# A change to a kernel

A Trainium2 kernel in Tile. Each change is traced through the code before it is run; then its result is given, and at the end why.

## The inputs

From the reference program:

~~~python
D_MODEL = 1024
BATCH = 1
SEQ = 1024
DEPTH = 2
HEAD_DIM = 64
N_HEADS = D_MODEL // HEAD_DIM
HEADS_A = 3 * N_HEADS // 8
HEADS_B = N_HEADS // 4
KV_HEADS_B = HEADS_B // 2
HEADS_C = N_HEADS - HEADS_A - HEADS_B
DILATED_PAIRS = ((128, 1), (512, 4), (2048, 16))
WINDOW_B = 128
MLSTM_CHUNK = 64
CONV_WIDTH = 5
FORGET_BIAS_LO = 3.0
FORGET_BIAS_HI = 6.0
N_BUCKETS = 32
REL_MAX_DIST = 1024
D_FF = -(-8 * D_MODEL // (3 * 256)) * 256
PLE_DIM = 256
EPS = 1e-6
NEG = -1e30
COL_SIZES = (HEADS_A * HEAD_DIM,) * 3 + (HEADS_B * HEAD_DIM, KV_HEADS_B * HEAD_DIM, KV_HEADS_B * HEAD_DIM) + (HEADS_C * HEAD_DIM,) * 4 + (4 * HEADS_C,)
D_IN = sum(COL_SIZES)
kernel_name = "hybrid_dilated_swa_mlstm_encoder"
_drawn_inputs = setup_inputs
def setup_inputs(seed: int = 0) -> dict:
    key = jax.random.key(seed)
    ks = jax.random.split(key, 16)
    f32 = jnp.float32
    def nrm(k, shape, s):
        return jax.random.normal(k, shape, f32) * s
    fb = jnp.linspace(FORGET_BIAS_LO, FORGET_BIAS_HI, HEADS_C, dtype=f32)
    zb = jnp.zeros((HEADS_C,), f32)
    return {
        'x': nrm(ks[0], (BATCH, SEQ, D_MODEL), 1.0),
        'p': nrm(ks[1], (DEPTH, BATCH, SEQ, PLE_DIM), 1.0),
        'rel_bias': nrm(ks[2], (N_BUCKETS, HEADS_A + HEADS_B), 0.2),
        'attn_norm': 1.0 + nrm(ks[3], (DEPTH, D_MODEL), 0.05),
        'w_in': nrm(ks[4], (DEPTH, D_MODEL, D_IN), D_MODEL ** -0.5),
        'qk_conv': nrm(ks[5], (DEPTH, CONV_WIDTH, 2 * HEADS_C * HEAD_DIM), CONV_WIDTH ** -0.5),
        'gate_bias': jnp.concatenate([zb, fb, zb, fb])[None] + nrm(ks[6], (DEPTH, 4 * HEADS_C), 0.1),
        'sink_logits': nrm(ks[7], (DEPTH, HEADS_B), 0.5),
        'mlstm_norm': 1.0 + nrm(ks[8], (DEPTH, HEADS_C * HEAD_DIM), 0.05),
        'w_out': nrm(ks[9], (DEPTH, D_MODEL, D_MODEL), D_MODEL ** -0.5),
        'ffn_norm': 1.0 + nrm(ks[10], (DEPTH, D_MODEL), 0.05),
        'w_up': nrm(ks[11], (DEPTH, D_MODEL, 2 * D_FF), D_MODEL ** -0.5),
        'w_down': nrm(ks[12], (DEPTH, D_FF, D_MODEL), D_FF ** -0.5),
        'ple_proj': nrm(ks[13], (DEPTH, PLE_DIM, D_MODEL), PLE_DIM ** -0.5),
        'ple_gate': nrm(ks[14], (DEPTH, D_MODEL, D_MODEL), D_MODEL ** -0.5),
        'final_norm': 1.0 + nrm(ks[15], (D_MODEL,), 0.05),
    }
def setup_inputs(seed=0):
    import zlib
    import numpy as np
    out = dict(_drawn_inputs(seed))
    spreads = {}
    factors = {'sink_logits': 64.0, 'rel_bias': 2.682}
    for name, (base, spread) in spreads.items():
        noise = np.random.default_rng([zlib.crc32(name.encode()), seed]).standard_normal(out[name].shape)
        drawn = base * np.exp(spread * noise) if base else spread * noise
        out[name] = __import__('jax').numpy.asarray(drawn.astype(out[name].dtype))
    for name, factor in factors.items():
        out[name] = (out[name] * factor).astype(out[name].dtype)
    return out
~~~

## The kernel

This version passes the check below. Parts that the changes do not touch are left out, as marked.

~~~python
import math
from contextlib import ExitStack
import numpy as np
import concourse.bass as bass
import concourse.tile as tile
from concourse import bacc as _bacc
from concourse import mybir
from concourse._compat import with_exitstack
from concourse.bass_utils import run_bass_kernel_spmd
from concourse.masks import make_identity
F32 = mybir.dt.float32
F32R = mybir.dt.float32r
AF = mybir.ActivationFunctionType
OP = mybir.AluOpType
AX = mybir.AxisListType
PSUM = bass.MemoryType.PSUM
DRAM = bass.MemoryType.DRAM
P = 128
S = 1024
D = 1024
DEPTH = 2
HD = 64
HA, HB, HC = 6, 4, 6
DFF = 2816
NFF = DFF // P
PLE = 256
NB = 32
EPS = 1e-6
NEG = -1e30
KT = D // P
NCH = S // P
GROUPS = ((64, 1, 1), (64, 4, 1), (128, 8, 2), (128, 1, 1))
FFN_CHUNKS = (8, 6, 6, 2)
NHEAD = 2
NLATE = 2
NIN = 26
def ap_of(base, dims, offset):
    return bass.AP(base.tensor, base.offset + offset, dims)
def mix(*streams):
    live = [[0.0, i, g, rate] for i, (g, rate) in enumerate(streams)]
    now = 0.0
    while live:
        for s in sorted(live, key=lambda e: e[:2]):
            try:
                cost = next(s[2])
            except StopIteration:
                live.remove(s)
                break
            if cost is not None:
                now = max(now, s[0])
                s[0] += cost * s[3]
                break
            s[0] = max(s[0], now)
        else:
            raise RuntimeError("every stream waits for another")
def drain(g):
    for _ in g:
        pass
class Trunk:
    def __init__(self, ctx, tc, t):
        self.tc, self.nc, self.t = tc, tc.nc, t
        self.pinned = False
        ent = ctx.enter_context
        self.const = ent(tc.tile_pool(name="const", bufs=1))
        self.big = ent(tc.tile_pool(name="big", bufs=16))
        self.rhs = ent(tc.tile_pool(name="rhs", bufs=32))
        self.sm = ent(tc.tile_pool(name="sm", bufs=2))
        self.ps = ent(tc.tile_pool(name="ps", bufs=1, space=PSUM))
        self.dram = ent(tc.tile_pool(name="dram", bufs=1, space=DRAM))
        self.att = None
        self.n = 0
        self.jobs = []
        self.njob = 0
        self.idma = 0
        self.isplit = 0
        self.wslot = self.slot
        self.beside = False
        self.weng = None
        self.spare = []
        self.ahead = 2
        self.raw = {}
        self.hl = {}
    def nm(self, s):
        self.n += 1
        return f"{s}{self.n}"
    def slot(self, s, dt=F32):
        return self.big.tile([P, S], dt, tag="s4", name=self.nm(s))
    def aslot(self, s, dt=F32):
        return self.att.tile([P, S], dt, tag="a4", name=self.nm(s), bufs=7)
    def half(self, s, dt=F32):
        return self.sm.tile([P, 512], dt, tag="s2", name=self.nm(s), bufs=10)
    def bank(self, s, tag="a"):
        return self.ps.tile([P, 512], F32, tag=tag, name=self.nm(s), bufs=6 if tag == "a" else 2)
    def pairs(self, n, s, pool=None):
        pool = pool or self.rhs
        return [[tuple(pool.tile([P, 512], F32R, tag="hl", name=self.nm(s)) for _ in range(2)) for _ in range(2)]
                for _ in range(n)]
    def split(self, pair, src, cs=slice(0, 512), eng=None):
        nc = self.nc
        hi, lo = pair
        self.pin(nc.scalar.copy(hi[:, cs], src))
        self.pin((eng or nc.vector).tensor_tensor(lo[:, cs], src, hi.bitcast(F32)[:, cs], OP.subtract))
    def pin(self, ins):
        if self.pinned:
            self.tc.keep_in_program_order(ins)
    def plan(self, shape, *srcs):
        self.jobs.append((shape, srcs))
    def load(self, j):
        nc = self.nc
        while self.idma < len(self.jobs):
            shape, srcs = self.jobs[self.idma]
            if self.idma > j + (self.ahead if len(srcs) == 1 else 1):
                break
            n = math.prod(shape)
            ws = []
            for src in srcs:
                w = self.slot("wr")
                dst = w[:, :n]
                if len(shape) == 2:
                    dst = dst.rearrange("p (f c) -> p f c", f=shape[0])
                nc.sync.dma_start(dst, src)
                ws.append(w)
            self.raw[self.idma] = ws, n
            self.idma += 1
    def fetch(self, j, further=1):
        self.load(j)
        while self.isplit < len(self.jobs) and self.isplit <= j + further:
            if len(self.jobs[self.isplit][1]) > 1:
                break
            (w,), n = self.raw.pop(self.isplit)
            hl = self.wslot("wh", F32R), self.wslot("wl", F32R)
            self.split(hl, w[:, :n], slice(0, n), self.weng)
            self.hl[self.isplit] = hl
            self.isplit += 1
    def factors(self, j, skip=0):
        nc = self.nc
        self.load(j)
        (a, b), _ = self.raw.pop(j)
        self.isplit = j + 1
        ops = self.hl[j] = []
        lo, hi = slice(0, 512), slice(512, 1024)
        def put(src):
            w = self.slot("wf", F32R)
            ops.append((w[:, lo], w[:, hi]))
            self.split(ops[-1], src)
        for cs in (lo, hi)[skip:]:
            put(a[:, cs])
            yield
        s1, s2 = (self.fs.tile([P, 512], F32, tag="s", name=self.nm("s")) for _ in range(2))
        nc.gpsimd.tensor_tensor(s1, b[:, lo], b[:, hi], OP.add)
        nc.gpsimd.tensor_tensor(s2, s1, a[:, lo], OP.subtract)
        put(s2)
        yield
        put(s1)
        yield
        nc.gpsimd.tensor_tensor(s2, a[:, hi], s2, OP.subtract)
        put(s2)
        yield
        nc.gpsimd.tensor_tensor(s1, a[:, lo], b[:, lo], OP.subtract)
        put(s1)
        yield
        put(b[:, hi])
    def take(self, further=1):
        j = self.njob
        self.njob += 1
        self.fetch(j, further)
        return self.hl.pop(j)
    def product(self, hl, rhs, hf, ps, c0=0):
        nc = self.nc
        hi, lo = hl
        n = len(rhs)
        for k, r in enumerate(rhs):
            rh, rl = r[hf]
            ks = slice(c0 + k * P, c0 + k * P + P)
            nc.tensor.matmul(ps, hi[:, ks], rh, start=k == 0, stop=False)
            nc.tensor.matmul(ps, hi[:, ks], rl, start=False, stop=False)
            nc.tensor.matmul(ps, lo[:, ks], rh, start=False, stop=k == n - 1)
            if k < n - 1:
                yield 650.0
    def dense(self, rhs, halves, *evacs, after=None, tag="d"):
        hls = [self.take(int(e is evacs[-1] and len(evacs) == 1)) for e in evacs]
        for hf in halves:
            for i, evac in enumerate(evacs):
                ps = self.bank("pd", tag)
                yield from self.product(hls[i], rhs, hf, ps)
                if after is not None:
                    after()
                    after = None
                evac(hf, slice(hf * 512, hf * 512 + 512), ps)
                yield 650.0
    def setup(self):
        nc, t, c = self.nc, self.t, self.const
        self.ident = c.tile([P, P], F32, name="ident")
        make_identity(nc, self.ident)
        one = self.half("one")[:, 0:P]
        nc.vector.memset(one, 1.0)
        self.ones = c.tile([P, P], F32R, name="ones")
        nc.vector.tensor_copy(self.ones, one)
        self.eps = c.tile([P, 1], F32, name="eps")
        nc.vector.memset(self.eps, EPS)
    def settings(self):
        nc, t, c = self.nc, self.t, self.const
        self.convw = c.tile([P, DEPTH, 6, 5], F32, name="convw")
        nc.sync.dma_start(self.convw, t["convw"])
        self.mnorm = c.tile([P, DEPTH, 3], F32, name="mnorm")
        nc.sync.dma_start(self.mnorm, t["mnorm"])
        nc.vector.tensor_scalar(self.mnorm, self.mnorm, 0.5, None, OP.mult)
        self.gbias = c.tile([64, DEPTH, 2], F32, name="gbias")
        nc.sync.dma_start(self.gbias, t["gbias"])
        self.sink = c.tile([P, DEPTH * HB], F32, name="sink")
        nc.sync.dma_start(self.sink, ap_of(t["sink"], [[0, P], [1, DEPTH * HB]], 0))
        self.nsink = c.tile([P, DEPTH * HB], F32, name="nsink")
        nc.vector.tensor_scalar(self.nsink, self.sink, -1.0, None, OP.mult)
    def tables(self):
        nc, t = self.nc, self.t
        n = 4 * (HA + HB)
        self.vecd = self.dram.tile([4, HA + HB, 512], F32, name="vecd")
        self.vrep = self.dram.tile([4, HA + HB, P, 512], F32, name="vrep")
        rb, oh, mk, rbr, ohr = (self.rhs.tile([P, 512], dt, tag="hl", name=self.nm("tb")) for dt in (F32, F32, F32, F32R, F32R))
        nc.sync.dma_start(oh, t["onehot"])
        nc.gpsimd.memset(rb[:, :n], 0.0)
        for g in range(4):
            nc.sync.dma_start(rb[g * NB : g * NB + NB, g * (HA + HB) : (g + 1) * (HA + HB)], t["rel_bias"])
        nc.sync.dma_start(mk[:n], t["bandmask"])
        nc.gpsimd.tensor_copy(ohr, oh)
        nc.vector.tensor_copy(rbr[:, :n], rb[:, :n])
        nc.vector.tensor_tensor(rbr[:, n : 2 * n], rb[:, :n], rbr[:, :n].bitcast(F32), OP.subtract)
        ps = self.bank("pv")
        for i in range(2):
            nc.tensor.matmul(ps[:n], rbr[:, i * n : i * n + n], ohr, start=i == 0, stop=i == 1)
        nc.vector.tensor_tensor(mk[:n], ps[:n], mk[:n], OP.add)
        nc.sync.dma_start(self.vecd.rearrange("g h c -> (g h) c"), mk[:n])
    def copies(self):
        nc = self.nc
        for g in range(4):
            h0, nh = (HA, HB) if g == 3 else (0, HA)
            nc.sync.dma_start(self.vrep[g, h0 : h0 + nh], ap_of(self.vecd, [[512, nh], [0, P], [1, 512]], (g * (HA + HB) + h0) * 512))
    def scratch(self):
        self.xd = self.dram.tile([KT, P, S], F32, name="xd")
        self.ud = self.dram.tile([3, S, HA * 66], F32, name="ud")
        self.yd = self.dram.tile([S, (HA + HC) * HD], F32, name="yd")
        self.sgd = self.dram.tile([3, P, S], F32, name="sgd")
        self.gd = self.dram.tile([NFF, P, S], F32, name="gd")
        self.md = self.dram.tile([64, S], F32, name="md")
        self.ad = self.dram.tile([64, NCH], F32, name="ad")
    def toeplitz(self, dst, g, h0, nh, width, shift, rows):
        src = ap_of(self.vrep, [[511, rows], [P * 512, nh], [1, width]], (g * (HA + HB) + h0) * P * 512 + shift)
        self.nc.sync.dma_start(dst, src)
    def squares(self, acc, xs, k):
        nc = self.nc
        a = acc[k % 2]
        if k < 2:
            nc.scalar.activation(a, xs, AF.Square)
        else:
            sq = self.half("sq")
            nc.scalar.activation(sq, xs, AF.Square)
            (nc.gpsimd if k in (2, 4) else nc.vector).tensor_tensor(a, a, sq, OP.add)
    def rsqrt(self, r, v, t, scale):
        nc = self.nc
        nc.scalar.activation(r, v, AF.Ln, scale=scale, bias=self.eps)
        nc.vector.tensor_scalar(t, v, -0.5 * scale, -0.5 * EPS, OP.mult, OP.add)
        nc.scalar.activation(r, r, AF.Exp, scale=-0.5)
        nc.vector.tensor_tensor(t, t, r, OP.mult)
        nc.vector.tensor_tensor(t, t, r, OP.mult)
        nc.vector.scalar_tensor_tensor(r, t, 1.5, r, OP.add, OP.mult)
    def logs(self):
        self.tc.keep_in_program_order(self.nc.scalar.preload_act_table_set("natural_log_exp_and_others"))
    def rstd(self, acc):
        nc = self.nc
        ps = self.bank("pn")
        for i, a in enumerate(acc):
            hl = self.half("ah", F32R), self.half("al", F32R)
            self.split(hl, a)
            nc.tensor.matmul(ps, self.ones, hl[0], start=i == 0, stop=False)
            nc.tensor.matmul(ps, self.ones, hl[1], start=False, stop=i == 1)
        r, t = self.half("rs"), self.half("rt")
        self.rsqrt(r, ps, t, 1.0 / D)
        return r
    def normalise(self, x, gi, acc, h, hf):
        return lambda: self.normed(x, gi, self.rstd(acc), h, hf)
    def normed(self, x, gi, r, h, hf):
        nc = self.nc
        cs = slice(hf * 512, hf * 512 + 512)
        for k in range(KT):
            y = self.half("ny")
            h[k][hf] = tuple(self.rhs.tile([P, 512], F32R, tag="hl", name=self.nm("h")) for _ in range(2))
            hi, lo = h[k][hf]
            nc.vector.scalar_tensor_tensor(y, x[k][:, cs], self.g[:, gi, k : k + 1], r, OP.mult, OP.mult)
            nc.scalar.copy(hi, y)
            if k % 2:
                nc.gpsimd.tensor_tensor(lo, y, hi.bitcast(F32), OP.subtract)
            else:
                nc.vector.tensor_tensor(lo, y, hi.bitcast(F32), OP.subtract)
    def ev_copy(self, dst, scale=None):
        nc = self.nc
        def f(hf, cs, ps):
            if self.r and self.beside:
                nc.scalar.copy(dst[:, cs], ps)
                nc.gpsimd.tensor_tensor(dst[:, cs], dst[:, cs], self.r[hf], OP.mult)
            elif self.r:
                nc.vector.scalar_tensor_tensor(dst[:, cs], ps, scale or 1.0, self.r[hf], OP.mult, OP.mult)
            elif scale is None:
                nc.scalar.copy(dst[:, cs], ps)
            else:
                nc.scalar.activation(dst[:, cs], ps, AF.Copy, scale=scale)
        return f
    def ev_parts(self, n, tls):
        def f(hf, cs, ps):
            s = 0.125 if n == "q" else 1.0
            if self.r:
                y = self.spare.pop() if self.spare else self.half("qk")
                self.nc.vector.scalar_tensor_tensor(y, ps, s, self.r[hf], OP.mult, OP.mult)
                ps, s = y, 1.0
            self.parts(n, tls, cs, ps, s)
        return f
# ... lines 316 to 329 left out
    def tokens(self, tl, g, T):
        if g == 0:
            return tl[:, T * P : T * P + P]
        if g == 1:
            return tl.rearrange("p (n r) -> p r n", r=4)[:, T // 2, (T % 2) * P : (T % 2) * P + P]
        return tl.rearrange("p (n r) -> p r n", r=8)[:, T, :]
    def values(self, vt, g, dst):
        nc = self.nc
        for i in range(2):
            ps = self.bank("pvt")
            for j in range(4):
                nc.tensor.transpose(ps[:, j * P : j * P + P], self.tokens(vt, g, 4 * i + j), self.ident)
            src = ps.rearrange("p (t h d) -> p t h d", t=4, h=2)
            if i:
                nc.scalar.copy(dst[:, 4:8, :, 0:64], src)
            else:
                nc.vector.tensor_copy(dst[:, 0:4, :, 0:64], src)
    def pipe(self, units, stages, lag):
        n = len(units)
        for i in range(n + lag[-1]):
            for s in range(len(stages) - 1, -1, -1):
                u = i - lag[s]
                if 0 <= u < n:
                    r = stages[s](units[u])
                    while r is None:
                        yield None
                        r = stages[s](units[u])
                    yield r
    def group_a(self, z):
# ... lines 359 to 361 left out
        def begin(p):
            va = self.att.tile([P, 3, NCH, 2, 65], F32, tag="va", name=self.nm("va"), bufs=2)
            nc.gpsimd.memset(va[:, :, :, :, 64:65], 1.0)
            vt = z.pop(("v", p))
            for g in range(3):
                self.values(vt, g, va[:, g])
            del vt
            b0, b1 = self.aslot("b"), self.aslot("b")
            self.toeplitz(b0[:, 0:512].rearrange("p (h w) -> p h w", h=2), 0, 2 * p, 2, 256, 191, P)
            bw = b0[:, 512:768].rearrange("p (h w) -> p h w", h=2)
# ... lines 372 to 374 left out
            self.toeplitz(b1[:, :768].rearrange("p (h w) -> p h w", h=2), 1, 2 * p, 2, 384, 127, P)
            st["b", p], st["v", p] = (b0, b1), va
        def bias(p, g, T, e):
            b0, b1 = st["b", p]
            if g == 0:
                return b0[:, 512 + e * P : 640 + e * P] if T == 7 else b0[:, e * 256 : e * 256 + 256]
            if g == 1:
                o = e * 384 + (0 if T % 2 else P)
                return b1[:, o : o + 256]
            return b0[:, 768 + e * P : 896 + e * P]
        def score(u):
            p, g, T = u
            cost = 0.0
            if g == 0 and T == 0:
                if ("k", p) not in z:
                    return None
# ... lines 391 to 393 left out
            us = self.sm.tile([P, 2, 66], F32, tag="us", name=self.nm("us"), bufs=6)
            wide = P if g == 2 or (g == 0 and T == 7) else 256
            pss = [self.bank("psc") for _ in range(2)]
            for i in range(2):
                for e in range(2):
# ... lines 399 to 401 left out
                    fl = dict(start=i == 0, stop=i == 1)
                    if g == 0 and T == 7:
                        nc.tensor.matmul(o[0:64], qt[:, 960:1024], kt[:, 896:1024], **fl)
                        nc.tensor.matmul(o[64:128], qt[:, 0:64].bitcast(F32), kt[:, 0:128].bitcast(F32), **fl)
# ... lines 406 to 418 left out
            st[u] = (pr, wide, us)
            if g == 2 and T == NCH - 1:
                z.pop(("q", p)), z.pop(("k", p)), st.pop(("b", p))
            return cost + 3.4 * wide
        def flip(u):
            pr, wide, us = st[u]
            pt = self.bank("ppt")
            n = 2 * wide
            for b in range(n // P):
                nc.tensor.transpose(pt[:, b * P : b * P + P], pr[:, b * P : b * P + P], self.ident)
            pT = self.half("pT")
            nc.scalar.copy(pT[:, :wide], pt[:, :wide])
            nc.vector.tensor_copy(pT[:, wide:n], pt[:, wide:n])
            st[u] = (pT, wide, us)
            return 109.0 * (n // P)
        def weigh(u):
            p, g, T = u
            pT, wide, us = st.pop(u)
            va = st["v", p][:, g]
            po = self.bank("po")
            for e in range(2):
                o = po[:, e * 65 : e * 65 + 65]
                w0 = e * wide
                if g == 0 and T == 7:
                    nc.tensor.matmul(o[0:64], pT[:, w0 : w0 + 64], va[:, 7, e, :], start=True, stop=True)
                    nc.tensor.matmul(o[64:128], pT[:, w0 + 64 : w0 + 128], va[:, 0, e, :], start=True, stop=True)
                elif g == 2:
                    nc.tensor.matmul(o, pT[:, w0 : w0 + P], va[:, T, e, :], start=True, stop=True)
                else:
                    t0 = T if g == 0 else (T // 2) * 2
                    nc.tensor.matmul(o, pT[:, w0 : w0 + P], va[:, t0, e, :], start=True, stop=False)
                    nc.tensor.matmul(o, pT[:, w0 + P : w0 + 256], va[:, t0 + 1, e, :], start=False, stop=True)
            nc.vector.tensor_copy(us[:, :, 0:65], po[:, :130].rearrange("p (e d) -> p e d", e=2))
            flat = us.rearrange("p e d -> p (e d)")
            ud = self.ud[g][:, p * 132 : p * 132 + 132]
            if g == 0 and T < 7:
                nc.sync.dma_start(ud[64 + T * P : 192 + T * P], flat)
            elif g == 0:
# ... lines 457 to 460 left out
            else:
                nc.sync.dma_start(ud.rearrange("(n r) c -> r n c", r=8)[T], flat)
            if g == 2 and T == NCH - 1:
                st.pop(("v", p))
            return 213.0 * 2 * (wide // P)
        yield from self.pipe(units, (score, flip, weigh), (0, 2, 4))
    def combine_a(self):
        nc = self.nc
        def join(T, w, u):
            nc.vector.reciprocal(w[:, 3], u[:, :, 64])
            y = self.half("ya")
            nc.vector.tensor_tensor(y[:, :384].rearrange("p (h d) -> p h d", d=HD), u[:, :, 0:64],
                                    w[:, 3].unsqueeze(2).broadcast_to([P, HA, HD]), OP.mult)
            nc.sync.dma_start(self.yd[T * P : T * P + P, 0:384], y[:, :384])
        last = None
        for T in range(NCH):
# ... lines 477 to 482 left out
            w = self.sm.tile([P, 4, HA], F32, tag="w3", name=self.nm("w3"))
# ... lines 484 to 498 left out
    def group_b(self, li, z, yT):
# ... lines 500 to 502 left out
        def begin():
            n = NCH * 2 * 65
            tile = self.att.tile([P, 3 * n], F32, tag="va", name=self.nm("va"), bufs=2)
            bs = [tile[:, n + i * 768 : n + i * 768 + 768] for i in range(2)]
            for i in range(2):
                self.toeplitz(bs[i].rearrange("p (h w) -> p h w", h=2), 3, HA + 2 * i, 2, 384, 127, P)
            va = tile[:, :n].rearrange("p (t h d) -> p t h d", t=NCH, h=2)
            nc.gpsimd.memset(va[:, :, :, 64:65], 1.0)
            more = self.att.tile([P, 3, S], F32R, tag="va", name=self.nm("qk"), bufs=2)
            room = [more[:, i] for i in range(3)] + [self.aslot("qk", F32R) for _ in range(3)]
            room += [self.slot("qk", F32R) for _ in range(2)]
            kb, qb = z.pop("kb"), [z.pop("qb0"), z.pop("qb1")]
            st["k"], st["q"] = room[:2], [room[2:5], room[5:8]]
            for hf in range(2):
                cs = slice(hf * 512, hf * 512 + 512)
                self.parts("k", st["k"], cs, kb[:, cs])
                for a, tls in zip(qb, st["q"]):
                    self.parts("q", tls, cs, a[:, cs])
            self.values(z.pop("vb"), 0, va)
            st["b"], st["v"] = bs, va
        def span(T):
            t0 = max(T - 1, 0)
            return t0, min(T + 2, NCH) - t0
        def score(u):
# ... lines 527 to 531 left out
            if h == 0:
                st["m", T] = self.sm.tile([P, HB], F32, tag="mb", name=self.nm("mb"), bufs=4)
# ... lines 534 to 536 left out
            n = nt * P
            ps = self.bank("psc")
            q, k = st["q"][h % 2], st["k"][h // 2]
            ts, ks = slice(T * P, T * P + P), slice(t0 * P, t0 * P + n)
# ... lines 541 to 549 left out
        def flip(u):
# ... lines 551 to 553 left out
            pr = st[u]
            pt = self.bank("ppt")
            for b in range(nt):
                nc.tensor.transpose(pt[:, b * P : b * P + P], pr[:, b * P : b * P + P], self.ident)
# ... lines 558 to 564 left out
        def weigh(u):
# ... lines 566 to 568 left out
            if h == 0:
                st["o", T] = self.bank("po")
            po = st["o", T]
            o = po[:, h * 65 : h * 65 + 65]
# ... lines 573 to 586 left out
        def turn(u):
# ... lines 588 to 590 left out
            y = st.pop(("y", T))
            pt = self.bank("pyt")
            for f in range(2):
                nc.tensor.transpose(pt[:, f * P : f * P + P], y[:, f * P : f * P + P], self.ident)
            cs = slice((T % 4) * P, (T % 4) * P + P)
            for f in range(2):
                self.split(yT[6 + f][T // 4], pt[:, f * P : f * P + P], cs)
            if T == NCH // 2 - 1:
                z["y0"] = True
            return 218.0
        yield from self.pipe(units, (score, flip, weigh, turn), (0, 2, 4, 7))
    def turn(self, li, yT):
        nc = self.nc
        for i in range(2):
# ... lines 605 to 611 left out
            for f in range(6):
                if f >= 3:
                    sg = self.half("sg")
                    nc.sync.dma_start(sg, self.sgd[f - 3][:, i * 512 : i * 512 + 512])
                pt = self.bank("pyt")
                for j in range(4):
                    nc.tensor.transpose(pt[:, j * P : j * P + P], ys[j][:, f * P : f * P + P], self.ident)
                if f >= 3:
                    nc.vector.scalar_tensor_tensor(sg, pt, self.mnorm[:, li, f - 3 : f - 2], sg, OP.mult, OP.mult)
                    self.split(yT[f][i], sg)
                else:
                    self.split(yT[f][i], pt)
                yield 436.0
    def conv(self, li, j, z):
# ... lines 626 to 638 left out
    def gates(self, li, ig, fg):
        nc = self.nc
        R = 64
# ... lines 642 to 659 left out
            def v(x):
                return x[rr] if st == 1 else x[rr, ::-1]
# ... lines 662 to 664 left out
        ex = self.sm.tile([64, 3, NCH], F32, tag="gex", name=self.nm("gex"), bufs=1)
# ... lines 666 to 687 left out
        self.cols = self.sm.tile([P, NCH, 4, 2, HC], F32, tag="cols", name=self.nm("cols"), bufs=1)
        for i, q in enumerate((q1, q2)):
            for n in range(2):
                ps = self.bank("pgc")
                for c in range(4):
                    nc.tensor.transpose(ps[:, c * P : c * P + P], q[:, (4 * n + c) * P : (4 * n + c) * P + P], self.ident)
# ... lines 694 to 697 left out
        self.alt = self.sm.tile([P, 2, 3, NCH], F32, tag="alt", name=self.nm("alt"), bufs=1)
# ... lines 699 to 701 left out
    def group_c(self, li, va, q, k):
        nc = self.nc
        cols = self.cols
        self.rc = self.sm.tile([P, NCH, HC], F32, tag="rc", name=self.nm("rc"), bufs=1)
        st = self.att.tile([P, NCH, 3, 2, 65], F32, tag="va", name=self.nm("cst"), bufs=2)
        nc.gpsimd.memset(st[:, 0, :, 0], 0.0)
        nc.gpsimd.memset(st[:, NCH - 1, :, 1], 0.0)
        def local(c, d):
            pk = self.bank("pk")
            for f in range(3):
                nc.tensor.transpose(pk[:, f * P : f * P + P], k[f][:, c * P : c * P + P], self.ident)
            ke = self.half("ke")
            nc.vector.tensor_tensor(ke[:, :384].rearrange("p (h d) -> p h d", d=HD), pk[:, :384].rearrange("p (h d) -> p h d", d=HD),
                                    cols[:, c, 1, d].unsqueeze(2).broadcast_to([P, HC, HD]), OP.mult)
            return ke
        def advance(c, d, ke):
            pl = self.bank("pl")
            for p in range(3):
                nc.tensor.matmul(pl[:, p * 130 : p * 130 + 130], ke[:, p * P : p * P + P],
                                 va[:, p, c].rearrange("p h d -> p (h d)"), start=True, stop=True)
            n = c + 1 - 2 * d
            new, old = st[:, n, :, d], st[:, c, :, d]
            nc.vector.tensor_tensor(new, old, self.alt[:, d, :, c : c + 1].broadcast_to([P, 3, 65]), OP.mult)
            pv = pl[:, :390].rearrange("p (a e x) -> p a e x", a=3, e=2)
            for o in range(2):
                hp = slice(o * 64, o * 64 + 64)
                nc.vector.tensor_tensor(new[hp], new[hp], pv[hp, :, o], OP.add)
        steps = [(c if d == 0 else NCH - 1 - c, d) for c in range(NCH - 1) for d in range(2)]
        pend = []
        for s in steps:
            pend.append((s, local(*s)))
            yield 330.0
            if len(pend) > 2:
                (c, d), ke = pend.pop(0)
                advance(c, d, ke)
# ... lines 737 to 741 left out
        def decay(c):
            e = [self.aslot("ee")[:, : HC * P].rearrange("p (h t) -> p h t", t=P) for _ in range(2)]
            for d in range(2):
                sg = 1 - 2 * d
                nc.sync.dma_start(e[d], ap_of(self.md, [[0, P], [S, HC], [1, P]], 32 * d * S + c * P))
                nc.vector.tensor_tensor(e[d], e[d], cols[:, c, 2, d].unsqueeze(2).broadcast_to([P, HC, P]), OP.add)
                nc.gpsimd.affine_select(out=e[d], in_=e[d], pattern=[[0, HC], [sg, P]], compare_op=OP.is_ge, fill=NEG,
                                        base=0, channel_multiplier=-sg)
                nc.scalar.activation(e[d], e[d], AF.Exp)
            keep["e", c] = e
            return 1.0
        def score(c):
            e = keep["e", c]
            cs = slice(c * P, c * P + P)
            for i in range(2):
                ps = self.bank("pss")
                hp = slice(i * 64, i * 64 + 64)
                for j in range(3):
                    nc.tensor.matmul(ps[:, j * P : j * P + P], k[j][hp, cs], q[j][hp, cs], start=True, stop=True)
                sv = ps[:, :384].rearrange("p (h t) -> p h t", t=P)
                for d in range(2):
                    ev = e[d][:, i::2]
                    nc.vector.scalar_tensor_tensor(ev, sv, 1.0 / 32, ev, OP.mult, OP.mult)
            it = self.aslot("it")[:, : HC * 130].rearrange("p (h d x) -> p h d x", d=2, x=65)
            for i in range(2):
                ps = self.bank("psi")
                hp = slice(i * 64, i * 64 + 64)
                for j in range(3):
# ... lines 770 to 777 left out
        def weigh(c):
            pt, it = keep.pop(("e", c)), keep.pop(("p", c))
            for d in range(2):
                ps = self.bank("pso")
                for h in range(HC):
                    nc.tensor.matmul(ps[:, h * 65 : h * 65 + 65], pt[d][:, h], va[:, h // 2, c, h % 2, :], start=True, stop=True)
                nc.vector.tensor_tensor(it[:, :, d], it[:, :, d], ps[:, :390].rearrange("p (h x) -> p h x", h=HC), OP.add)
            den = self.sm.tile([P, HC, 2], F32, tag="den", name=self.nm("den"))
# ... lines 786 to 828 left out
    def mixers(self, li, h, after, yT, x):
# ... lines 830 to 832 left out
        def plain(*names, new=self.slot, after=None):
            evs, tls = [], {}
            for n in names:
                if n[0] in ("q", "k") and len(n) == 2 and n != "kb":
                    tls[n] = [new("z", F32R) for _ in range(3 if n[0] == "q" else 2)]
                    evs.append(self.ev_parts(n[0], tls[n]))
                else:
                    tls[n] = new("z")
                    evs.append(self.ev_copy(tls[n], 0.125 if n[0] == "q" else None))
            yield from self.dense(h, hs, *evs, after=after)
            z.update(tls)
        if self.r:
            spare = self.att.tile([P, 4, 512], F32, tag="va", name=self.nm("qk"), bufs=2)
            self.spare = [spare[:, i] for i in range(4)]
        drain(plain(("v", 0), ("q", 0), ("k", 0), new=self.aslot, after=after))
        def project():
            ig, fg = self.slot("ig"), self.slot("fg")
            def evg(hf, cs, ps):
                for dst, p0 in ((ig, 0), (fg, 64)):
                    if self.r:
                        nc.vector.tensor_tensor(dst[0:64, cs], ps[p0 : p0 + 64], self.r[hf][p0 : p0 + 64], OP.mult)
                    else:
                        nc.scalar.copy(dst[0:64, cs], ps[p0 : p0 + 64])
# ... lines 856 to 858 left out
            for p in (1, 2):
                for n in "vqk":
                    yield from plain((n, p), new=self.aslot if p == 2 and n != "v" else self.slot)
            while ("q", 2) in z and ("v", 2) in z:
                yield None
            vc = self.att.tile([P, 3, NCH, 2, 65], F32, tag="va", name=self.nm("vc"), bufs=2)
# ... lines 865 to 880 left out
                def evo(hf, cs, ps):
                    if self.r:
                        nc.vector.tensor_tensor(tl[:, cs], ps, self.r[hf], OP.mult)
                        ps = tl[:, cs]
                    nc.scalar.activation(tl[:, cs], ps, AF.Tanh, scale=0.5)
                    nc.vector.tensor_scalar(tl[:, cs], tl[:, cs], 1.0, None, OP.add)
                    nc.sync.dma_start(self.sgd[j][:, cs], tl[:, cs])
# ... lines 888 to 892 left out
        def side():
            while "gates" not in z:
                yield None
            yield from self.gates(li, *z.pop("gates"))
            z["cols"] = True
            while "ua" not in z:
                yield None
            yield from self.combine_a()
        def attend():
            yield from self.group_a(z)
            z["ua"] = True
            while "qc" not in z or "cols" not in z:
                yield None
            yield from self.group_c(li, z["vc"], z["qc"], z["kc"])
            z["done"] = True
        mix((attend(), 0.85), (project(), 1.0), (side(), 1.0))
        for _ in range(KT):
            yT.append([tuple(self.rhs.tile([P, 512], F32R, tag="hl", name=self.nm("y")) for _ in range(2)) for _ in range(2)])
        drain(self.turn(li, yT))
        src = self.t["x"] if li == 0 else self.xd
        acc = self.half("acc"), self.half("acc")
        rt, norm, hl = {}, [], []
        def stream(f):
            xt = self.slot("x")
            nc.sync.dma_start(xt, src[f])
            x.append(xt)
        def add(f, hf, ps):
            cs = slice(hf * 512, hf * 512 + 512)
            nc.vector.tensor_tensor(x[f][:, cs], x[f][:, cs], ps, OP.add)
        def rest(f, hf, acc):
            cs = slice(hf * 512, hf * 512 + 512)
            ps = self.bank("pd")
            yield from self.product(hl[f // 4], yT[6:], hf, ps, (f % 4) * 256)
            add(f, hf, ps)
            nc.sync.dma_start(self.xd[f][:, cs], x[f][:, cs])
            self.squares(acc, x[f][:, cs], f)
            yield 650.0
        def first():
# ... lines 931 to 933 left out
            late = []
            self.wslot = self.aslot
            for f in range(KT - NLATE, KT):
                stream(f)
                late.append(self.take(int(f < KT - 1)))
            self.wslot = self.slot
            hl.extend((self.take(), self.take(0)))
            def lates(hf):
                for i, w in enumerate(late):
                    ps = self.bank("pd", "d")
                    yield from self.product(w, yT[:6], hf, ps)
                    add(KT - NLATE + i, hf, ps)
                    yield 650.0
                    for _ in range(2):
                        if norm:
                            next(norm[0], None)
# ... lines 950 to 959 left out
    def layer(self, li, h, after):
        nc, t, tc = self.nc, self.t, self.tc
        yT, x = [], []
        with tc.tile_pool(name=f"att{li}", bufs=1) as self.att:
            acc, rt, norm, rest = self.mixers(li, h, after, yT, x)
        fill = self.factors(self.njob)
        next(fill), next(fill)
        acc = self.half("acc"), self.half("acc")
        for f in range(KT):
            drain(rest(f, 1, acc))
            next(norm, None)
        drain(norm)
        del yT, rest
        with tc.tile_pool(name=f"fs{li}", bufs=2) as self.fs, tc.tile_pool(name=f"ffn{li}", bufs=24) as gp:
            return self.feed(li, x, acc, rt, gp, fill)
    def right(self, x, gi, r, rt, gp=None):
        nc = self.nc
        r = r()
        hf = int(gp is not None)
# ... lines 979 to 981 left out
        def put(name, src, k, pool=self.rhs, eng=nc.vector):
            hi, lo = (pool.tile([P, 512], F32R, tag="hl", name=self.nm("r")) for _ in range(2))
            nc.scalar.copy(hi, src)
            eng.tensor_tensor(lo, src, hi.bitcast(F32), OP.subtract)
            rt.setdefault(name, []).append((hi, lo))
        def norm(k):
            xs = x[k][:, cs]
            nc.vector.scalar_tensor_tensor(xs, xs, self.g[:, gi, k : k + 1], r, OP.mult, OP.mult)
# ... lines 990 to 1015 left out
    def part(self, w, right):
        nc = self.nc
        hi, lo = w
        ps = self.bank("pd")
        for k, (rh, rl) in enumerate(right):
            ks = slice(k * P, k * P + P)
            nc.tensor.matmul(ps, hi[:, ks], rh, start=k == 0, stop=False)
            nc.tensor.matmul(ps, hi[:, ks], rl, start=False, stop=False)
            nc.tensor.matmul(ps, lo[:, ks], rh, start=False, stop=k == KT // 2 - 1)
        return ps
    def silu(self, g):
        self.tc.keep_in_program_order(self.nc.scalar.activation(g, g, AF.Silu))
    def head(self, ps):
        nc = self.nc
        g, u = self.half("g"), self.half("g")
        nc.scalar.copy(u, ps[0])
        nc.vector.tensor_tensor(g, u, ps[1], OP.add)
        return g, u
# ... lines 1034 to 1046 left out
        ps = self.part(ops[3], rt["t3"])
# ... lines 1048 to 1051 left out
        for hf, (g, t) in enumerate(((g0, u), (g1, v))):
# ... lines 1053 to 1055 left out
    def feed(self, li, x, acc, rt, gp, fill):
        nc, t = self.nc, self.t
        hs = (0, 1)
        j0, after = self.njob, None
        self.njob += NFF
        ps = [self.part(w, rt[n]) for w, n in zip(self.hl[j0], ("b11", "b21"))]
        r = self.rstd(acc)
        heads = [self.head(ps)]
        for f in range(1, 1 + NHEAD):
            ops = []
            for cs in (slice(0, 512), slice(512, 1024)):
                a, hi, lo = (gp.tile([P, 512], dt, tag="hl", name=self.nm("wf")) for dt in (F32, F32R, F32R))
                nc.sync.dma_start(a, t["w_up"][li, f, :, cs])
                self.split((hi, lo), a)
                ops.append((hi, lo))
            heads.append(self.head([self.part(w, rt[n]) for w, n in zip(ops, ("b11", "b21"))]))
# ... lines 1072 to 1075 left out
        for f in range(NFF):
            ops = self.hl.pop(j0 + f)
            fill = self.factors(j0 + f + 1, 2 * (f < NHEAD)) if f < NFF - 1 else iter(())
            if f <= NHEAD:
# ... lines 1080 to 1088 left out
        def gather(f, pool, gs):
            g = self.pairs(1, "g", pool)[0]
            for hf in hs:
                gr = self.half("gr")
                nc.sync.dma_start(gr, self.gd[f][:, hf * 512 : hf * 512 + 512])
                self.split(g[hf], gr)
            gs.append(g)
        f0, gs = 0, []
# ... lines 1097 to 1109 left out
                    def ev(hf, cs, ps):
                        nc.vector.tensor_tensor(x[o][:, cs], x[o][:, cs], ps, OP.add)
# ... lines 1112 to 1118 left out
        for k in range(PLE // P):
            for hf in hs:
                pr = self.half("pr")
                nc.sync.dma_start(pr, t["p"][li, k, :, hf * 512 : hf * 512 + 512])
                self.split(pp[k][hf], pr)
        pw = self.pairs(2, "pw", gp)
        for i in range(4):
            pr = self.half("pr")
            nc.sync.dma_start(pr.rearrange("p (f c) -> p f c", f=2), t["ple_proj"][li, 2 * i : 2 * i + 2].rearrange("f p c -> p f c"))
            self.split(pw[i // 2][i % 2], pr)
        xp = [[None, None] for _ in range(KT)]
        hl = [self.take(), self.take()]
        for hf in hs:
            cs = slice(hf * 512, hf * 512 + 512)
            for o in range(KT):
                ps = self.bank("pd")
                drain(self.product(hl[o // 4], gs, hf, ps, (o % 4) * 256))
                nc.vector.tensor_tensor(x[o][:, cs], x[o][:, cs], ps, OP.add)
                xp[o][hf] = tuple(self.rhs.tile([P, 512], F32R, tag="hl", name=self.nm("xp")) for _ in range(2))
                self.split(xp[o][hf], x[o][:, cs])
        del gs, hl
        hn = [[None, None] for _ in range(KT)]
        for hf in hs:
            acc = self.half("acc"), self.half("acc")
            cs = slice(hf * 512, hf * 512 + 512)
            for f in range(KT):
                pe = self.bank("pe")
                drain(self.product(pw[f // 4][(f // 2) % 2], pp, hf, pe, (f % 2) * 256))
                def ev(hf, cs, ps):
                    tg = self.half("tg")
                    nc.scalar.activation(tg, ps, AF.Tanh, scale=0.5)
                    if f == KT - 1:
                        self.logs()
                    nc.vector.scalar_tensor_tensor(tg, tg, 1.0, pe, OP.add, OP.mult)
                    nc.vector.scalar_tensor_tensor(x[f][:, cs], tg, 0.5, x[f][:, cs], OP.mult, OP.add)
                    self.squares(acc, x[f][:, cs], f)
                    if li < DEPTH - 1:
                        if hf:
                            nc.sync.dma_start(self.xd[f], x[f])
                drain(self.dense(xp, (hf,), ev))
            if li < DEPTH - 1:
                after = self.normalise(x, 2 * li + 2, acc, hn, hf)
                if hf == 0:
                    after()
            else:
                r = self.rstd(acc)
                for k in range(1, KT, 3):
                    nc.scalar.activation(x[k][:, cs], x[k][:, cs], AF.Copy, scale=self.g[:, 4, k : k + 1])
                for k in range(KT):
                    if k % 3 == 1:
                        nc.gpsimd.tensor_tensor(x[k][:, cs], x[k][:, cs], r, OP.mult)
                    else:
                        nc.vector.scalar_tensor_tensor(x[k][:, cs], x[k][:, cs], self.g[:, 4, k : k + 1], r, OP.mult, OP.mult)
                    nc.sync.dma_start(self.out[k, :, cs], x[k][:, cs])
        return hn, after
    def trunk(self, out):
        nc, t = self.nc, self.t
        self.out = out
        self.scratch()
        self.g = self.const.tile([P, 5, KT], F32, name="gains")
        nc.sync.dma_start(self.g, t["norms"])
        x = [self.slot("x") for _ in range(KT)]
        self.plan_all()
        self.load(-2)
        for hf in range(2):
            cs = slice(hf * 512, hf * 512 + 512)
            for k in range(KT):
                nc.sync.dma_start(x[k][:, cs], t["x"][k, :, cs])
            if hf == 0:
                self.setup()
                self.load(0)
        h = [[None, None] for _ in range(KT)]
        self.r = [None, None]
        def split(hf):
            cs = slice(hf * 512, hf * 512 + 512)
            last = None
            for k in range(KT):
                y = self.half("ny")
                self.pin(nc.vector.tensor_scalar(y, x[k][:, cs], self.g[:, 0, k : k + 1], None, OP.mult))
                if hf == k == 0:
                    self.fetch(-1)
                h[k][hf] = tuple(self.rhs.tile([P, 512], F32R, tag="hl", name=self.nm("h")) for _ in range(2))
                if last:
                    self.split(*last)
                last = h[k][hf], y, slice(0, 512), nc.gpsimd if k % 2 else nc.vector
            self.split(*last)
        def scale(hf):
            acc = self.half("acc"), self.half("acc")
            for k in range(KT):
                self.squares(acc, x[k][:, hf * 512 : hf * 512 + 512], k)
            self.r[hf] = self.rstd(acc)
        self.pinned = True
        split(0)
        def after():
            self.pinned = False
            self.settings()
            self.logs()
            scale(0)
            self.tables()
            split(1)
            scale(1)
            x.clear()
            self.copies()
        for li in range(DEPTH):
            h, after = self.layer(li, h, after)
            self.r = None
@with_exitstack
def trunk_kernel(ctx, tc, t, out):
    Trunk(ctx, tc, t).trunk(out)
def bucket_table():
    half_b = NB // 2
    exact = half_b // 2
    onehot = np.zeros((4, NB, 512), np.float32)
    mask = np.full((4, 512), NEG, np.float32)
    for g, (half, dil, step) in enumerate(GROUPS):
        for rel in range(-255, 256):
            if abs(rel) > half or rel % step:
                continue
            n = abs(rel * dil)
            large = exact + int(np.float32(np.log(np.float32(max(n, 1)) / np.float32(exact))) / math.log(1024 / exact) * (half_b - exact))
            b = (half_b if rel > 0 else 0) + (n if n < exact else min(large, half_b - 1))
            onehot[g, b, rel + 255] = 1.0
            mask[g, rel + 255] = 0.0
    return onehot, mask
def lay_weight(w):
    l, kk, ff = w.shape
    return np.ascontiguousarray(
        w.reshape(l, kk // P, P, ff // P, P).transpose(0, 3, 2, 1, 4).reshape(l, ff // P, P, kk))
def layout(x, p, rel_bias, attn_norm, w_in, qk_conv, gate_bias, sink_logits, mlstm_norm, w_out, ffn_norm, w_up, w_down,
           ple_proj, ple_gate, final_norm):
    a = lambda v: np.asarray(v, np.float32)
    x, p, w_in, gate_bias = a(x), a(p), a(w_in), a(gate_bias)
    qa, ka, va, qb, kb, vb, qc, kc, vc, oc, gc = np.split(w_in, np.cumsum([384, 384, 384, 256, 128, 128, 384, 384, 384, 384]), axis=2)
    qb = np.concatenate([qb[:, :, h * 64 : h * 64 + 64] for h in (0, 2, 1, 3)], axis=2)
    gw = np.zeros((DEPTH, D, P), np.float32)
    gb = np.zeros((64, DEPTH, 2), np.float32)
    for i, r in enumerate((0, 64, 32, 96)):
        gw[:, :, r : r + HC] = gc[:, :, i * HC : i * HC + HC]
        gb[r % 64 : r % 64 + HC, :, r // 64] = gate_bias[:, i * HC : i * HC + HC].T
    heads = [w[:, :, i * P : i * P + P] for i in range(3) for w in (va, qa, ka)]
    col = lambda v: a(v).reshape(-1, KT, P).transpose(2, 0, 1)
    an, fn = col(attn_norm), col(ffn_norm)
    onehot, mask = bucket_table()
    w_out = a(w_out)
    w_out = np.concatenate([w_out[:, 0:384], w_out[:, 640:1024], w_out[:, 384:640]], axis=1)
    return {
        "x": np.ascontiguousarray(x[0].T).reshape(KT, P, S),
        "p": np.ascontiguousarray(p[:, 0].transpose(0, 2, 1)).reshape(DEPTH, PLE // P, P, S),
        "rel_bias": a(rel_bias),
        "norms": np.ascontiguousarray(np.stack([an[:, 0], fn[:, 0], an[:, 1], fn[:, 1], col(final_norm)[:, 0]], axis=1)),
        "w_in": lay_weight(np.concatenate(
            heads[:3] + [gw] + heads[3:] + [vc, kc, qc, oc, vb, kb, qb], axis=2)),
        "convw": np.ascontiguousarray(a(qk_conv).reshape(DEPTH, 5, 6, P).transpose(3, 0, 2, 1)[:, :, [3, 4, 5, 0, 1, 2]]),
        "gbias": gb,
        "sink": a(sink_logits),
        "mnorm": np.ascontiguousarray(a(mlstm_norm).reshape(DEPTH, 3, P).transpose(2, 0, 1)),
        "w_out": lay_weight(w_out),
        "w_up": lay_weight(a(w_up)),
        "w_down": lay_weight(a(w_down)),
        "ple_proj": lay_weight(a(ple_proj)),
        "ple_gate": lay_weight(a(ple_gate)),
        "onehot": onehot.reshape(4 * NB, 512),
        "bandmask": np.repeat(mask, HA + HB, axis=0),
    }
def kernel(**inputs):
    arrays = layout(**inputs)
    nc = _bacc.Bacc("TRN2", target_bir_lowering=False, num_devices=1)
    t = {k: nc.dram_tensor(k, v.shape, mybir.dt.from_np(v.dtype), kind="ExternalInput").ap() for k, v in arrays.items()}
    out = nc.dram_tensor("out_0_dram", (KT, P, S), F32, kind="ExternalOutput").ap()
    with tile.TileContext(nc) as tc:
        trunk_kernel(tc, t, out)
    r = run_bass_kernel_spmd(nc, [arrays], core_ids=[0])
    y = np.asarray(r.results[0]["out_0_dram"])
    return np.ascontiguousarray(y.reshape(D, S).T).reshape(1, S, D)
~~~

## The check

Each version is built for the chip and then run in the instruction-level simulator with its race detector on. The run must end, and the outputs must be finite and agree with the reference within bounds. A version can fail by a data race, a semaphore race, a deadlock, NaN or inf, wrong values, a read of memory that it has not written, or a refusal by the build. The simulator fills memory that was never written with NaN and refuses most reads of bytes that still belong to an earlier tile. Tile gives a tile its slot at its first write; tiles of one tag take their slots in the order in which the code first writes them, while other ready work may be reordered; a deadlock over slots is found when the kernel is built. The race detector takes semaphore waits and drains, with what follows from them, as order. Queue order serves between TensorE's matmuls and transposes, except in the row-tile case below; on another engine it does not order a compute instruction's write after an earlier compute instruction's read, whatever the distance. It also counts as data races, when nothing orders them, two engines on one PSUM bank and 32-partition quadrant, reads included; two matmuls from different row tiles of one tiling mode into one bank and quadrant; and two Pool instructions in which different Q7 cores both read or both write the same 16 partitions, the cores being counted from each operand's start partition. A wait on an engine's compute instruction covers its earlier compute instructions. Most reads of SBUF or PSUM bytes last written under another tensor's name are refused, padding included.

## Change 1, to the kernel above

~~~diff
--- before.py
+++ after.py
@@ -181,7 +181,7 @@
         hls = [self.take(int(e is evacs[-1] and len(evacs) == 1)) for e in evacs]
         for hf in halves:
             for i, evac in enumerate(evacs):
-                ps = self.bank("pd", tag)
+                ps = self.bank("pd", "a" if len(evacs) == 3 and (i == 2 or hf) else tag)
                 yield from self.product(hls[i], rhs, hf, ps)
                 if after is not None:
                     after()
@@ -216,7 +216,10 @@
         n = 4 * (HA + HB)
         self.vecd = self.dram.tile([4, HA + HB, 512], F32, name="vecd")
         self.vrep = self.dram.tile([4, HA + HB, P, 512], F32, name="vrep")
-        rb, oh, mk, rbr, ohr = (self.rhs.tile([P, 512], dt, tag="hl", name=self.nm("tb")) for dt in (F32, F32, F32, F32R, F32R))
+        tb = self.att.tile([P, 3, 512], F32, tag="va", name=self.nm("tb"), bufs=2)
+        rb, oh, mk = (tb[:, i] for i in range(3))
+        tr = self.aslot("tr", F32R)
+        ohr, rbr = tr[:, 0:512], tr[:, 512:]
         nc.sync.dma_start(oh, t["onehot"])
         nc.gpsimd.memset(rb[:, :n], 0.0)
         for g in range(4):
@@ -1210,12 +1213,12 @@
         self.pinned = True
         split(0)
         def after():
+            split(1)
             self.pinned = False
-            self.settings()
             self.logs()
             scale(0)
+            self.settings()
             self.tables()
-            split(1)
             scale(1)
             x.clear()
             self.copies()
~~~

### Trace

1. Hunks.
   - `dense`: with three evacs, the bank tag becomes "a" for `i == 2` and for all of `hf == 1`. "a" has 6 buffers and "d" has 2.
   - `tables`: five "hl" tiles become one att tile of tag "va" (2 slots) and one `aslot` of tag "a4" (7 slots).
   - `after`: `split(1)` moves to the front, ahead of `self.pinned = False`, and `settings` moves behind `scale(0)`.

2. Do the PSUM tags run out in `dense`? Tags hold 6 + 2 = 8 banks. Trip (hf 0, i 0) uses "d", and `after()` runs between its product and its evac. `rstd` and `tables` inside it take "a" banks, each read by vector or scalar work that does not need the held "d" bank. Trips (0,1) "d", (0,2) "a" and (1,0..2) "a" follow, and each evac frees its bank. Two live tiles never share a bank, so no collision arises either.

3. Are the new table operands legal and written? `tb[:, i]` is [128, 512], and `tr` is 1024 wide with `ohr` and `rbr` as its halves. `rb[:, :40]` is memset on all partitions before its DMAs. `oh` is filled from 128 rows, and `mk[:40]` from 40 rows. `rbr[:, :80]` is written before the two matmuls with M = 40. Pool touches only SBUF. No unwritten byte is read.

4. "va" and "a4" order. `tb` is written first; `spare` is first written at the q evac; `va` of pair 0 then takes the slot of `tb`, free after the store to `vecd`. In "a4", `tr` plus v (1), q (3) and k (2) make exactly 7. `b0` and `b1` follow, served by `tr` (done after its matmuls) and by `vt` (done after `values`). No cycle shows here, though `begin` is partly left out.

5. "hl": `split(0)` writes 16 tiles and `split(1)` 16 more, which is the full 32. The tables no longer use this tag, so moving `split(1)` forward does not overflow it. `self.r[hf]` is still set by `scale` before the evac of either half reads it. `settings` is still emitted before any printed use of its tiles.

6. What does the wider pinned region do? `pin` calls `keep_in_program_order` on the `tensor_scalar` of `split` and on both instructions of every `self.split`. The three `take` calls in the first `dense` also run pinned. Their weight tiles share tag "s4", 16 slots, with the eight `x` tiles.

7. "s4" by hand, with the printed `ahead = 2`:
   - `load(-2)` writes wr0; x0..x7 follow; `load(0)` writes wr1 and wr2. That makes 11.
   - `fetch(-1)` writes wh0 and wl0: 13, then wr0 is free: 12.
   - `take` of job 0 adds nothing.
   - `take` of job 1 loads wr3 (13) and writes wh1 and wl1 (15), then wr1 is free: 14.
   - `take` of job 2 loads wr4 (15) and writes wh2 (16). wl2 would be the 17th.

8. Who can free a slot for wl2? wr2 is the source of the subtract that writes wl2, so not wr2. wr3 and wr4 wait for later jobs, whose "s4" writes follow. wh0, wl0, wh1 and wl1 are also read at `hf == 1`, which needs `h[k][1]` from `split(1)`. An `x[k]` is free only after `split(1)` and the squares of `scale(1)` read its second half. Every route passes through `split(1)`.

9. Before the change that resolved: `split(1)` came after `self.pinned = False`, so its vector instructions could be scheduled ahead of the pinned subtract into wl2. Now `nc.vector.tensor_scalar(y, x[k][:, cs], ...)` for hf 1 is pinned on the same engine and written later than that subtract. The subtract waits for a slot, the slot waits for `split(1)`, and `split(1)` waits for the subtract's place in program order. That is a cycle.

10. Is anything able to open it? `plan_all` and three lines at the head of `mixers` are left out; they could in principle alter `ahead` or the jobs. The printed `self.load(-2)` fetches job 0 only when `ahead` is at least 2, which fits the count. The exact force of `keep_in_program_order` is not printed, and the Trainium skill does not say.

11. Weighing. Banks, operands, "va", "a4" and "hl" all close. The one finding is the 17th "s4" tile behind a pinned vector order, met when the build allots slots, before any value exists. The forecast is a deadlock found at build. The doubt lies in how strictly pinned instructions are held to one another.

Verdict before the run: it deadlocks (chance of passing: 40 in 100).

### Result

The version deadlocked.

~~~text
DeadlockException: Deadlock detected!
Tile gex2536_13002 (needed by I-13003, InstMemset from kernel.py::670) is waiting for a slot of tag 'gex' of pool 'sm' (bufs=1); all of that tag's slots are held by gex221_1020.
Tile wl51_193 (needed by I-195, InstTensorTensor from kernel.py::102) is waiting for a slot of tag 's4' of pool 'big' (bufs=16); all of that tag's slots are held by wh14_124, wh47_186, wh50_192, wl15_125, wl48_187, wr12_112, wr46_184, wr49_190, x1_81, x2_82, x3_83, x4_84, x5_85, x6_86, x7_87, x8_88.
If the tiles on a line above must be live at the same time, raise bufs= for their tag or give some of them another tag.
  line 1291, in kernel: with tile.TileContext(nc) as tc:
~~~

## Trying a fix

Steps 7 to 9 found this fault: `wl51` is the 17th tile of tag `s4`, whose 16 slots are `wr12`, `wh14`, `wl15`, `wr46` to `wh50` and `x1` to `x8`. The pinned `split(1)` closes the cycle. The `gex2536` line, held by `gex221`, is likely a consequence.

~~~diff
--- before.py
+++ after.py
@@ -1214,6 +1214,6 @@
         split(0)
         def after():
+            self.pinned = False
             split(1)
-            self.pinned = False
             self.logs()
             scale(0)
~~~

With `self.pinned` cleared first, `split(1)` and `scale(1)` can run while the subtract into `wl51` waits, as in the passing version, so `x1` becomes free. The early place of `split(1)`, the new table tiles and the bank tags stay. `hl` holds exactly 32 tiles, and `a4` reaches 7 with `tr`. The remaining risk is a later slot cycle in left-out lines, or an unseen user of three evacs, which the first deadlock hid; it seems the smaller weight. Chance of passing: 82 in 100.

The patched version passed the check.

The run confirms that ending the pinned region before `split(1)` cures the deadlock; the patched version was not run on a chip. The `gex` line vanished too, which fits the reading as a consequence. The patch gives up the kept order of the second half's splits and keeps their earlier place in the code. The fears about left-out lines were guesses. The bank-tag and table hunks passed only together with the rest.

## Why change 1 failed

The deciding rule joins slots given at first write, from the check's text, with the order that `keep_in_program_order` holds, which the code requests and the two runs bear out. A kept write must not need a slot that only work kept behind it on its engine can free. Before the change, `split(1)` stood after `self.pinned = False`, so it could run while that write waited.

On a chip. The build stops while the instructions are being ordered, so no program exists and nothing reaches a chip.

The trace in hindsight. The forecast was right, and steps 7 to 9 decided it: their count agrees with the message's holders. The result settles the doubt of step 10 as far as this case goes: the kept order was strict enough to close the cycle, and the left-out `plan_all` and head of `mixers` do not open it. The pass of the patched version bears out step 9, since only the place of `self.pinned = False` was changed.

Step 4 rested partly on the left-out lines of `begin`; the pass shows no fault of "va" or "a4". The trace did not foresee the line on tag `gex`, which went away with the cycle and so was no separate fault.

To carry over. When work that releases slots is moved into a region kept in program order, count the tag's live tiles, prefetched ones included, at each earlier kept write. If one of those writes needs a slot that only moved work kept behind it on its engine can free, the build deadlocks.
